# A change to a kernel

A Trainium2 kernel in Tile. Each change is traced through the code before it is run; then its result is given, and at the end why.

## The inputs

From the reference program:

~~~python
D_MODEL = 1024
BATCH = 1
SEQ = 512
DEPTH = 4
N_MIXERS = 3
RMS_EPS = 1e-6
LN_EPS = 1e-5
CONV_WIDTH = 3
SGU_CHUNK = 128
SGU_HALF = 2 * D_MODEL
SGU_GROUPS = 8
SGU_GROUP_DIM = SGU_HALF // SGU_GROUPS
RET_HEADS = 4
RET_QK_DIM = D_MODEL // RET_HEADS
RET_V_DIM = 2 * D_MODEL // RET_HEADS
RET_CHUNK = 128
ROPE_BASE = 10000.0
D_FF = -(-8 * D_MODEL // (3 * 256)) * 256
N_CONV = (DEPTH + 2) // 3
N_SGU = (DEPTH + 1) // 3
N_RET = DEPTH // 3
kernel_name = "hybrid_conv_sgu_retention_trunk"
_drawn_inputs = setup_inputs
def setup_inputs(seed: int = 0) -> dict:
    key = jax.random.key(seed)
    ks = jax.random.split(key, 20)
    f32 = jnp.float32
    nrm = lambda k, shape, scale: jax.random.normal(k, shape, f32) * scale
    D = D_MODEL
    return {
        "x": nrm(ks[0], (BATCH, SEQ, D), 1.0),
        "norm_mix_g": 1.0 + nrm(ks[1], (DEPTH, D), 0.01),
        "norm_ffn_g": 1.0 + nrm(ks[2], (DEPTH, D), 0.01),
        "final_norm_g": 1.0 + nrm(ks[3], (D,), 0.01),
        "conv_w_in": nrm(ks[4], (N_CONV, D, 3 * D), D ** -0.5),
        "conv_w": nrm(ks[5], (N_CONV, CONV_WIDTH, D), CONV_WIDTH ** -0.5),
        "conv_w_out": nrm(ks[6], (N_CONV, D, D), D ** -0.5),
        "sgu_w_in": nrm(ks[7], (N_SGU, D, 2 * SGU_HALF), D ** -0.5),
        "sgu_ln_g": 1.0 + nrm(ks[8], (N_SGU, SGU_HALF), 0.01),
        "sgu_ln_b": nrm(ks[9], (N_SGU, SGU_HALF), 0.01),
        "sgu_w_s": nrm(ks[10], (N_SGU, SGU_GROUPS, SGU_CHUNK, SGU_CHUNK), SGU_CHUNK ** -0.5),
        "sgu_b_s": 1.0 + nrm(ks[11], (N_SGU, SGU_GROUPS, SGU_CHUNK), 0.1),
        "sgu_w_out": nrm(ks[12], (N_SGU, SGU_HALF, D), SGU_HALF ** -0.5),
        "ret_w_in": nrm(ks[13], (N_RET, D, 6 * D), D ** -0.5),
        "ret_w_out": nrm(ks[14], (N_RET, 2 * D, D), (2 * D) ** -0.5),
        "ffn_w_gate": nrm(ks[15], (DEPTH, D, D_FF), D ** -0.5),
        "ffn_w_up": nrm(ks[16], (DEPTH, D, D_FF), D ** -0.5),
        "ffn_w_down": nrm(ks[17], (DEPTH, D_FF, D), D_FF ** -0.5),
    }
def setup_inputs(seed=0):
    import zlib
    import numpy as np
    out = dict(_drawn_inputs(seed))
    spreads = {}
    factors = {'norm_ffn_g': 4.336,
     'final_norm_g': 36.062,
     'sgu_ln_g': 64.0,
     'sgu_ln_b': 64.0,
     'sgu_b_s': 7.499}
    for name, (base, spread) in spreads.items():
        noise = np.random.default_rng([zlib.crc32(name.encode()), seed]).standard_normal(out[name].shape)
        drawn = base * np.exp(spread * noise) if base else spread * noise
        out[name] = __import__('jax').numpy.asarray(drawn.astype(out[name].dtype))
    for name, factor in factors.items():
        out[name] = (out[name] * factor).astype(out[name].dtype)
    return out
~~~

## The kernel

This version passes the check below.

~~~python
import math
from contextlib import ExitStack, contextmanager
from functools import partial
import numpy as np
import concourse.bacc as bacc
import concourse.bass as bass
import concourse.tile as tile
from concourse import mybir
from concourse.bass_utils import run_bass_kernel_spmd
F32 = mybir.dt.float32
F32R = mybir.dt.float32r
AF = mybir.ActivationFunctionType
ALU = mybir.AluOpType
PSUM = bass.MemoryType.PSUM
P = 128
D = 1024
T = 512
DEPTH = 4
NB = D // P
NT = T // P
FF = 2816
NF = FF // P
H = T // 2
FF_PARTS = ((0, 2), (2, 5), (5, 8), (8, 11))
SGU = 2048
GROUPS = 8
HEADS = 4
QK = 256
VD = 512
RMS_EPS = 1e-6
LN_EPS = 1e-5
LAG = 3
AHEAD = 4
class Kernel:
    def __init__(self, ctx, tc, a):
        self.tc, self.nc, self.a = tc, tc.nc, a
        pool = lambda name, bufs, **kw: ctx.enter_context(tc.tile_pool(name=name, bufs=bufs, **kw))
        self.const = pool("const", 1)
        self.xp = pool("xp", 1)
        self.opp = pool("opp", 16)
        self.raw = pool("raw", 4)
        self.wp = pool("wp", 4)
        self.tmp = pool("tmp", 3)
        self.mcp = pool("mcp", 4)
        self.small = pool("small", 1)
        self.mm = pool("mm", 6, space=PSUM)
        self.aux = pool("aux", 1, space=PSUM)
        self.rps = pool("rps", 1, space=PSUM)
        self.chunks, self.ready, self.next = [], {}, 0
        self.late = self.w7 = None
        self.held = []
    @contextmanager
    def dense(self):
        with (
            self.tc.tile_pool(name="w7", bufs=4, reuse_waits="tile") as self.w7,
            self.tc.tile_pool(name="sums", bufs=2, reuse_waits="tile") as self.sums,
            self.tc.tile_pool(name="hid", bufs=6, reuse_waits="tile") as self.hid,
        ):
            yield
        self.w7 = None
    @contextmanager
    def mixed(self):
        with self.tc.tile_pool(name="blk", bufs=29, reuse_waits="tile") as self.blk:
            yield
    def block(self, name, dt=F32):
        return self.blk.tile([P, T], dt, tag="blk", name=name)
    def pair(self, name, dt=F32R):
        return self.opp.tile([P, 2 * T], dt, tag="op", name=name)
    def temp(self, name, width=2 * T):
        return self.tmp.tile([P, width], F32, tag="tmp", name=name)
    def acc(self, name):
        return self.mm.tile([P, T], F32, tag="mm", name=name)
    def plan(self, src, nk, width):
        self.chunks.append((src, nk, width))
    def plan7(self, src):
        self.chunks.append((src, 0, 0))
    def prepare(self, i):
        nc = self.nc
        src, nk, width = self.chunks[i]
        if nk == 0:
            return self.prepare7(i)
        n = nk * width
        raw = self.raw.tile([P, n], F32, tag="raw", name=f"raw{i}")
        nc.sync.dma_start(raw, src)
        h = self.wp.tile([P, n], F32R, tag="h", name=f"wh{i}")
        nc.scalar.copy(h, raw)
        l = self.wp.tile([P, n], F32R, tag="l", name=f"wl{i}")
        nc.vector.tensor_sub(l, raw, h.bitcast(F32))
        return (h.rearrange("p (k m) -> p k m", k=nk), l.rearrange("p (k m) -> p k m", k=nk))
    def prepare7(self, i):
        nc = self.nc
        src = self.chunks[i][0]
        out = [[] for _ in range(8)]
        for half in range(2):
            raw = self.raw.tile([P, NB // 4, 4, P], F32, tag="raw", name=f"raw{i}{half}")
            nc.sync.dma_start(raw, src[half])
            sums = self.sums.tile([P, NB // 4, 4, P], F32, tag="sums", name=f"sums{i}{half}")
            a11, a12, a22, a21 = (raw[:, :, j] for j in range(4))
            s1, s2, s3, s4 = (sums[:, :, j] for j in range(4))
            nc.gpsimd.tensor_add(s1, a21, a22)
            nc.gpsimd.tensor_sub(s2, s1, a11)
            nc.gpsimd.tensor_sub(s4, a12, s2)
            nc.vector.tensor_sub(s3, a11, a21)
            for x, n, first, pool in ((raw, 3, 0, self.w7), (sums, 4, 3, self.wp)):
                h, l = (pool.tile([P, NB // 4, n, P], F32R, tag=part, name=f"w{part}{i}{half}{n}") for part in "hl")
                self.split(x[:, :, :n], h, l)
                for j in range(n):
                    out[first + j] += [(h[:, k, j], l[:, k, j]) for k in range(NB // 4)]
        return out
    def weights(self):
        i = self.next
        for j in range(i, min(i + AHEAD, len(self.chunks))):
            seven = self.chunks[j][1] == 0
            if j > i and seven and not self.w7:
                break
            if j not in self.ready:
                self.ready[j] = self.prepare(j)
            if j > i and seven:
                break
        self.next += 1
        return self.ready.pop(i)
    def split(self, src, h, l):
        self.nc.scalar.copy(h, src)
        self.nc.vector.tensor_sub(l, src, h.bitcast(F32))
    def split_block(self, src, name):
        h, l = self.block(name + "h", F32R), self.block(name + "l", F32R)
        self.split(src, h, l)
        return h, l
    def product(self, ps, terms, first=True, last=True, more=False):
        nc = self.nc
        seq = []
        for lh, ll, rh, rl in terms[:-1]:
            seq += [(lh, rh), (lh, rl)]
        seq += [(ll, rh) for lh, ll, rh, rl in terms[:-1]]
        lh, ll, rh, rl = terms[-1]
        seq += [(lh, rh), (lh, rl), (ll, rh)]
        for i, (x, y) in enumerate(seq):
            nc.tensor.matmul(
                ps, x, y, start=first and i == 0, stop=last and i == len(seq) - 1, skip_group_check=more
            )
    def columns(self, name, acts):
        ps = self.acc(name)
        nk = 0
        while nk < len(acts):
            h, l = self.weights()
            n = h.shape[1]
            self.product(
                ps,
                [(h[:, k], l[:, k], acts[nk + k][0], acts[nk + k][1]) for k in range(n)],
                nk == 0,
                nk + n == len(acts),
            )
            nk += n
        return ps
    def columns7(self, name, then, hold=False):
        nc = self.nc
        w = self.weights()
        c1, c5, c2 = (self.acc(name + n)[:, :H] for n in "152")
        m1, u2, m5 = (self.mcp.tile([P, H], F32, tag="mc", name=name + "m") for i in range(3))
        xs, xt = self.xs, self.xt
        def part(ps, slot, op, at, first):
            at = slice(at * H, (at + 1) * H)
            self.product(
                ps,
                [(*w[slot][k], o[0][:, at], o[1][:, at]) for k, o in enumerate(op)],
                first,
                more=not first,
            )
        part(c1, 0, xs, 1, True)
        nc.scalar.copy(m1, c1)
        part(c5, 3, xt, 0, True)
        nc.scalar.copy(m5, c5)
        self.finish(hold)
        y = self.temp(name + "y")
        part(c1, 4, xt, 1, False)
        nc.scalar.copy(u2, c1)
        part(c2, 1, xs, 3, True)
        nc.vector.tensor_add(y[:, H : 2 * H], c2, m1)
        part(c5, 6, xs, 2, False)
        nc.vector.tensor_add(y[:, :H], c5, u2)
        part(c1, 5, xt, 2, False)
        nc.vector.tensor_add(y[:, 2 * H : 3 * H], c1, m5)
        def end():
            part(c1, 2, xt, 3, False)
            self.held.append(partial(then, y, c1))
        self.late = end
    def finish(self, hold=False):
        end, self.late = self.late, None
        if end:
            end()
        if not hold:
            for then in self.held:
                then()
            self.held = []
    def rows(self, name, acts):
        out = [self.acc(f"{name}{c}") for c in range(NT)]
        nk = 0
        while nk < len(acts):
            h, l = self.weights()
            n = h.shape[1]
            for c in range(NT):
                t = slice(c * P, (c + 1) * P)
                self.product(
                    out[c],
                    [(acts[nk + k][0][:, t], acts[nk + k][1][:, t], h[:, k], l[:, k]) for k in range(n)],
                    nk == 0,
                    nk + n == len(acts),
                )
            nk += n
        return out
    def squares(self, src):
        nc = self.nc
        sq = self.temp("sq")
        nc.scalar.activation(sq, src, AF.Square)
        if self.sum is None:
            self.sum = self.small.tile([P, T], F32, tag="sum", name="sum", bufs=1)
            nc.gpsimd.tensor_scalar_add(sq[:, T:], sq[:, T:], RMS_EPS * D / P)
            nc.gpsimd.tensor_add(self.sum, sq[:, :T], sq[:, T:])
        else:
            nc.gpsimd.tensor_add(self.sum, self.sum, sq[:, :T])
            nc.gpsimd.tensor_add(self.sum, self.sum, sq[:, T:])
    def rsqrt(self, ps, out, t):
        nc = self.nc
        nc.scalar.sqrt(out, ps)
        nc.vector.reciprocal(out, out)
        nc.vector.tensor_mul(t, out, out)
        nc.vector.scalar_tensor_tensor(t, t, -0.5, ps, ALU.mult, ALU.mult)
        nc.vector.scalar_tensor_tensor(out, t, 1.5, out, ALU.add, ALU.mult)
    def scale_of(self, total, mean, r, t, parts=1):
        ps = self.aux.tile([P, T], F32, tag="aux", name="scale")
        self.tc.keep_in_program_order(self.nc.tensor.matmul(ps, mean, total, start=True, stop=True))
        for i in range(parts):
            s = slice(i * T // parts, (i + 1) * T // parts)
            self.rsqrt(ps[:, s], r[:, s], t[:, s])
        return r
    def scale_in_psum(self):
        t = self.hid.tile([P, 2 * T], F32, tag="hid", name="rs")
        r = self.scale_of(self.sum, self.mean_d, t[:, :T], t[:, T:])
        ps = self.rps.tile([P, T], F32, tag="r", name="rps")
        self.nc.scalar.copy(ps, r)
        r2 = self.small.tile([P, H], F32, tag="r2", name="r2")
        self.nc.vector.tensor_copy(r2, r[:, H:])
        return ps, r2
    def scale_of_tokens(self, total, name):
        nc = self.nc
        ps = self.aux.tile([P, NT], F32, tag="aux", name=name + "ps")
        for c in range(NT):
            nc.tensor.matmul(ps[:, c : c + 1], total[:, c * P : (c + 1) * P], self.mean_d[:, :1], start=True, stop=True)
        r = self.small.tile([P, NT], F32, tag="rtok", name=name)
        t = self.small.tile([P, NT], F32, tag="rt", name=name + "t")
        self.rsqrt(ps, r, t)
        return r
    def operand(self, k, g, seven):
        nc = self.nc
        x = self.x[k]
        h, l = self.pair(f"xh{k}"), self.pair(f"xl{k}")
        gm = lambda b: self.gain[:, g * NB + 2 * k + b : g * NB + 2 * k + b + 1]
        self.xs[k] = (h, l)
        for b in range(2):
            s = slice(b * T, (b + 1) * T)
            nc.scalar.mul(h[:, s], x[:, s], gm(b))
            nc.vector.scalar_tensor_tensor(l[:, s], x[:, s], gm(b), h[:, s].bitcast(F32), ALU.mult, ALU.subtract)
        if not seven:
            return
        xg, xt = self.temp("xg"), self.temp("xt")
        for b in range(2):
            s = slice(b * T, (b + 1) * T)
            nc.gpsimd.tensor_scalar(xg[:, s], x[:, s], gm(b), None, ALU.mult)
        q = lambda t, i: t[:, i * H : (i + 1) * H]
        b12, b11, b22, b21 = (q(xg, i) for i in range(4))
        t1, t2, t3, t4 = (q(xt, i) for i in range(4))
        nc.vector.tensor_sub(t1, b12, b11)
        nc.gpsimd.tensor_sub(t2, b22, t1)
        nc.vector.tensor_sub(t3, b22, b12)
        nc.gpsimd.tensor_sub(t4, b21, t2)
        th, tl = self.pair(f"th{k}"), self.pair(f"tl{k}")
        self.split(xt, th, tl)
        self.xt[k] = (th, tl)
    def blocks(self):
        return [(h[:, s], l[:, s]) for h, l in self.xs for s in (slice(0, T), slice(T, 2 * T))]
    def leave(self, acts, g, seven=False, final=True, midway=None):
        nc = self.nc
        if final:
            self.xs, self.xt, self.sum = [None] * (NB // 2), [None] * (NB // 2), None
        self.finish()
        for m in range(NB):
            ps = self.columns("out", acts)
            if midway and m == 2:
                midway()
            x = self.x[m // 2]
            s = slice(m % 2 * T, (m % 2 + 1) * T)
            nc.vector.tensor_add(x[:, s], ps, x[:, s])
            if final and m % 2:
                if g is not None:
                    self.operand(m // 2, g, seven)
                self.squares(x)
    def times(self, out, y, c, f):
        nc = self.nc
        n = 3 * H
        nc.vector.tensor_mul(out[:, :n], y[:, :n], f[:, :n])
        nc.vector.tensor_mul(out[:, n:], c, f[:, n:])
    def normed(self, y, c):
        nc = self.nc
        r, r2 = self.r
        nc.vector.tensor_mul(y[:, :T], y[:, :T], r)
        nc.vector.tensor_mul(y[:, T : T + H], y[:, T : T + H], r[:, :H])
        nc.vector.tensor_mul(y[:, T + H :], c, r2)
    def normed_again(self, y):
        y = y.rearrange("p (b t) -> p b t", b=2)
        self.nc.vector.tensor_mul(y, y, self.r[0].unsqueeze(1).broadcast_to([P, 2, T]))
    def ffn(self, i, g, seven):
        nc = self.nc
        self.r = before = None
        for lo, hi in FF_PARTS:
            hid = []
            gate = []
            def gated(y, c, gate=gate):
                if self.r is None:
                    self.r = self.scale_in_psum()
                self.normed(y, c)
                nc.scalar.activation(y, y, AF.Silu)
                self.normed_again(y)
                gate.append(y)
            def upped(y, c, gate=gate, hid=hid):
                self.times(y, y, c, gate.pop())
                h = self.hid.tile([P, 2 * T], F32R, tag="hid", name="hidh")
                l = self.hid.tile([P, 2 * T], F32R, tag="hid", name="hidl")
                self.split(y, h, l)
                hid.extend([(h[:, :T], l[:, :T]), (h[:, T:], l[:, T:])])
            for m in range(lo, hi):
                self.columns7("pg", gated)
                if before:
                    self.leave(before, g, seven, False)
                    before = None
                self.columns7("pu", upped, m == 0)
            before = hid
        self.finish()
        self.leave(hid, g, seven)
    def conv(self, j, g, seven):
        nc = self.nc
        self.r = None
        cw = self.conv_w
        acts, got = [], []
        def first(y, c):
            if self.r is None:
                self.r = self.scale_in_psum()
            self.normed(y, c)
            self.normed_again(y)
            got.append(y)
        def second(y, c):
            cz = got.pop()
            self.times(cz, y, c, cz)
            got.append((cz, y))
        def third(m, y, c):
            cz, o = got.pop()
            tap = lambda b, k: cw[:, (j * NB + 2 * m + b) * 3 + k : (j * NB + 2 * m + b) * 3 + k + 1]
            for b in range(2):
                s = b * T
                nc.scalar.mul(o[:, s : s + T], cz[:, s : s + T], tap(b, 2))
                for k in (1, 0):
                    d = 2 - k
                    nc.vector.scalar_tensor_tensor(
                        o[:, s + d : s + T], cz[:, s : s + T - d], tap(b, k), o[:, s + d : s + T], ALU.mult, ALU.add
                    )
            self.normed_again(o)
            self.times(y, y, c, o)
            h = self.hid.tile([P, 2 * T], F32R, tag="hid", name="yh")
            l = self.hid.tile([P, 2 * T], F32R, tag="hid", name="yl")
            self.split(y, h, l)
            acts.extend([(h[:, :T], l[:, :T]), (h[:, T:], l[:, T:])])
        for m in range(NB // 2):
            self.columns7("pc", first)
            self.columns7("pz", second, m == 0)
            self.columns7("pb", partial(third, m))
            if m == 1:
                self.leave(acts[:2], g, final=False)
        self.finish()
        self.leave(acts[2:], g, seven)
    def sgu(self, j, g, seven):
        nc, a = self.nc, self.a
        cg = SGU // T
        acts = self.blocks()
        v, rt = [], None
        stats = self.small.tile([P, NT, cg, 6], F32, tag="stats", name="stats")
        for q in range(cg):
            ps = self.rows("pv", acts)
            if rt is None:
                rt = self.scale_of_tokens(self.sum, "rt")
                r = self.scale_of(self.sum, self.mean_d, self.block("r"), self.temp("rs", T))
            v.append([])
            for c in range(NT):
                if c % 2 == 0:
                    two = self.pair("v", F32)
                t = two[:, c % 2 * T : (c % 2 + 1) * T]
                nc.scalar.activation(t, ps[c], AF.Gelu, scale=rt[:, c : c + 1])
                nc.vector.bn_stats(stats[:, c, q], t)
                v[q].append(t)
        mv = self.small.tile([P, NT, 2], F32, tag="mv", name="mv")
        for c in range(NT):
            nc.vector.bn_aggr(mv[:, c], stats[:, c])
        rstd = self.small.tile([P, NT], F32, tag="rstd", name="rstd")
        t = self.small.tile([P, NT], F32, tag="rt", name="rstdt")
        nc.vector.tensor_scalar(mv[:, :, 1], mv[:, :, 1], LN_EPS, None, ALU.add)
        self.rsqrt(mv[:, :, 1], rstd, t)
        def layer_norm(q):
            gb = self.temp("gb")
            lg, lb = gb[:, :T], gb[:, T:]
            s = slice(q * T, (q + 1) * T)
            nc.sync.dma_start(lg, a["sgu_ln_g"][j, s].partition_broadcast(P))
            nc.sync.dma_start(lb, a["sgu_ln_b"][j, s].partition_broadcast(P))
            for c in range(NT):
                t = v[q][c]
                nc.vector.tensor_scalar(t, t, mv[:, c, 0:1], rstd[:, c : c + 1], ALU.subtract, ALU.mult)
                nc.gpsimd.tensor_mul(t, t, lg)
                nc.vector.tensor_add(t, t, lb)
        ws, bs = [], []
        for k in range(2):
            w = self.block("ws")
            w4 = w.rearrange("p (g t) -> p g t", t=P)
            nc.sync.dma_start(w4, a["sgu_w_s"][j, :, 4 * k : 4 * k + 4, :])
            nc.gpsimd.affine_select(
                w4, w4, pattern=[[0, 4], [1, P]], compare_op=ALU.is_ge, fill=0.0, base=0, channel_multiplier=-1
            )
            ws.append(w)
            b = self.block("bs")
            nc.sync.dma_start(b, a["sgu_b_s"][j].rearrange("g t -> (g t)")[k * T : (k + 1) * T].partition_broadcast(P))
            bs.append(b)
        for half in range(2):
            us, u = [], []
            for n in range(NB + LAG):
                m = half * NB + n
                if n < NB:
                    ps = self.columns("pu", acts)
                    u.append(self.block("u"))
                    nc.vector.tensor_mul(u[n], ps, r)
                    nc.scalar.activation(u[n], u[n], AF.Gelu)
                if m % 4 == 0 and n < NB:
                    layer_norm(m // 4)
                if n < LAG:
                    continue
                m -= LAG
                grp = m * P // (SGU // GROUPS)
                at = slice((grp % 4) * P, (grp % 4 + 1) * P)
                col = slice((m % 4) * P, (m % 4 + 1) * P)
                ps = self.acc("ps")
                for c in range(NT):
                    nc.tensor.matmul(
                        ps[:, c * P : (c + 1) * P], v[m // 4][c][:, col], ws[grp // 4][:, at], start=True, stop=True
                    )
                s = self.temp("s", T)
                nc.vector.tensor_add(
                    s.rearrange("p (c t) -> p c t", c=NT),
                    ps.rearrange("p (c t) -> p c t", c=NT),
                    bs[grp // 4][:, at].unsqueeze(1).broadcast_to([P, NT, P]),
                )
                nc.vector.tensor_mul(s, s, u[n - LAG])
                us.append(self.split_block(s, "us"))
            self.leave(us, g, seven, half == 1)
    def retention(self, j, g, seven):
        nc, a = self.nc, self.a
        acts = self.blocks()
        cs = self.pair("cs", F32)
        cos, sin = cs[:, :T], cs[:, T:]
        rr = self.pair("rr", F32)
        nc.sync.dma_start(cos, a["cos"])
        nc.sync.dma_start(sin, a["sin"])
        mean_v = self.block("mean_v")[:, :P]
        nc.gpsimd.memset(mean_v, 1.0 / VD)
        r = rt = None
        y = []
        for hd in range(HEADS):
            rot = []
            for which in ("q", "k"):
                p1 = self.columns(which + "1", acts)
                if r is None:
                    r = self.scale_of(self.sum, self.mean_d, rr[:, :T], rr[:, T:])
                    rt = self.scale_of_tokens(self.sum, "rt")
                    nc.vector.tensor_mul(cos, cos, r)
                    nc.vector.tensor_mul(sin, sin, r)
                p2 = self.columns(which + "2", acts)
                t13, t24 = self.pair("t13", F32), self.temp("t24")
                t1, t3, t2, t4 = t13[:, :T], t13[:, T:], t24[:, :T], t24[:, T:]
                nc.vector.tensor_mul(t1, p1, cos)
                nc.vector.tensor_mul(t2, p2, sin)
                nc.vector.tensor_sub(t1, t1, t2)
                nc.vector.tensor_mul(t3, p2, cos)
                nc.vector.tensor_mul(t4, p1, sin)
                nc.vector.tensor_add(t3, t3, t4)
                h, l = self.pair(which + "h"), self.pair(which + "l")
                self.split(t13, h, l)
                rot.append([(t13[:, s], h[:, s], l[:, s]) for s in (slice(0, T), slice(T, 2 * T))])
            q, k = rot
            pv = self.rows("pv", acts)
            v = []
            for c in range(NT):
                t = self.block("v") if c == NT - 1 else self.temp("v", T)
                nc.scalar.mul(t, pv[c], rt[:, c : c + 1])
                v.append(t if c == NT - 1 else self.split_block(t, "v"))
            dec = self.block("dec")
            nc.sync.dma_start(dec, a["decay"][hd])
            sc = []
            for c in range(NT):
                n = T - c * P
                ps = self.acc("ps")
                key, qry = slice(c * P, (c + 1) * P), slice(c * P, T)
                if c < NT - 1:
                    self.product(
                        ps[:, :n],
                        [(k[b][1][:, key], k[b][2][:, key], q[b][1][:, qry], q[b][2][:, qry]) for b in range(2)],
                    )
                    t = self.temp("s", T)
                else:
                    for b in range(2):
                        nc.tensor.matmul(ps[:, :n], k[b][0][:, key], q[b][0][:, qry], start=b == 0, stop=b == 1)
                    t = self.block("s")
                nc.vector.tensor_mul(t[:, :n], ps[:, :n], dec[:, :n])
                if c < NT - 1:
                    h, l = self.block("sh", F32R), self.block("sl", F32R)
                    nc.scalar.copy(h[:, :n], t[:, :n])
                    nc.vector.tensor_sub(l[:, :n], t[:, :n], h[:, :n].bitcast(F32))
                    sc.append((h, l))
                else:
                    sc.append(t)
            gate = []
            for e in range(VD // P):
                gate.append(self.gate(acts, r))
                if e < VD // P - 2:
                    continue
                for f in range(3) if e == VD // P - 2 else [3]:
                    ps = self.acc("po")
                    col = slice(f * P, (f + 1) * P)
                    for c in range(NT - 1):
                        n = T - c * P
                        self.product(
                            ps[:, c * P :],
                            [(v[c][0][:, col], v[c][1][:, col], sc[c][0][:, :n], sc[c][1][:, :n])],
                            c == 0,
                            False,
                        )
                    nc.tensor.matmul(ps[:, T - P :], v[-1][:, col], sc[-1][:, :P], start=False, stop=True)
                    if f == 0:
                        osum = self.block("osum")
                        nc.scalar.activation(osum, ps, AF.Square)
                        nc.gpsimd.tensor_scalar_add(osum, osum, RMS_EPS * VD / P)
                    else:
                        sq = self.temp("osq", T)
                        nc.scalar.activation(sq, ps, AF.Square)
                        nc.gpsimd.tensor_add(osum, osum, sq)
                    nc.vector.tensor_mul(gate[f], ps, gate[f])
            ro = rr[:, T:]
            scale = partial(self.scale_of, osum, mean_v, ro, self.temp("rs", T))
            if y and hd < HEADS - 1:
                self.leave(y, g, seven, False, scale)
                y = []
            else:
                scale()
            for e in range(VD // P):
                nc.vector.tensor_mul(gate[e], gate[e], ro)
                y.append(self.split_block(gate[e], "y"))
        self.leave(y, g, seven)
    def gate(self, acts, r):
        ps = self.columns("pg", acts)
        t = self.block("gate")
        self.nc.vector.tensor_mul(t, ps, r)
        self.nc.scalar.activation(t, t, AF.Silu)
        return t
    def plan_down(self, i, lo, hi):
        for m in range(NB):
            self.plan(self.a["ffn_w_down"][i, m][:, 2 * lo * P : 2 * hi * P], 2 * (hi - lo), P)
    def run(self):
        nc, a = self.nc, self.a
        for i in range(DEPTH):
            j, kind = divmod(i, 3)
            if kind == 0:
                for pairs, lo, hi in (((0, 1), 0, 2), ((2, 3), 2, NB)):
                    for m in pairs:
                        for part in (1, 2, 0):
                            self.plan7(a["conv_w_in"][j, part * NB // 2 + m])
                    for m in range(NB):
                        self.plan(a["conv_w_out"][j, m][:, lo * P : hi * P], hi - lo, P)
            elif kind == 1:
                for q in range(4):
                    for c in range(4):
                        self.plan(a["sgu_w_v"][j, q, c], 2, T)
                for half in range(2):
                    for m in range(half * NB, half * NB + NB):
                        self.plan(a["sgu_w_u"][j, m], NB, P)
                    for m in range(NB):
                        self.plan(a["sgu_w_out"][j, m, half], NB, P)
            else:
                for hd in range(HEADS):
                    for base in (0, NB):
                        for b in range(2):
                            self.plan(a["ret_w_qk"][j, base + 2 * hd + b], NB, P)
                    for c in range(4):
                        self.plan(a["ret_w_v"][j, hd, c], 2, T)
                    for e in range(4):
                        self.plan(a["ret_w_g"][j, 4 * hd + e], NB, P)
                    if 0 < hd < HEADS - 1:
                        for m in range(NB):
                            self.plan(a["ret_w_out"][j, m][:, (hd - 1) * VD : hd * VD], VD // P, P)
                for m in range(NB):
                    self.plan(a["ret_w_out"][j, m][:, (HEADS - 2) * VD :], 2 * VD // P, P)
            for m in range(NF // 2):
                self.plan7(a["ffn_w_gate"][i, m])
                for lo, hi in FF_PARTS:
                    if hi == m:
                        self.plan_down(i, lo, hi)
                self.plan7(a["ffn_w_up"][i, m])
            self.plan_down(i, *FF_PARTS[-1])
        half = NB // 2
        self.x = [self.xp.tile([P, 2 * T], F32, name=f"x{k}") for k in range(half)]
        self.xs, self.xt, self.sum = [None] * half, [None] * half, None
        self.gain = self.const.tile([P, (2 * DEPTH + 1) * NB], F32, name="gain")
        self.conv_w = self.const.tile([P, 2 * NB * 3], F32, name="conv_w")
        for k in range(half):
            nc.scalar.dma_start(
                self.x[k].rearrange("p (b t) -> p b t", b=2),
                a["x"][2 * k * P : 2 * (k + 1) * P, :].rearrange("(b p) t -> p b t", b=2),
            )
            if k == 0:
                nc.scalar.dma_start(self.gain, a["gain"])
        nc.scalar.dma_start(self.conv_w, a["conv_w"])
        self.mean_d = self.const.tile([P, P], F32, name="mean_d")
        nc.gpsimd.memset(self.mean_d, 1.0 / D)
        for k in range(half):
            self.operand(k, 0, True)
        for k in range(half):
            self.squares(self.x[k])
        with self.dense():
            self.conv(0, 1, True)
            self.ffn(0, 2, False)
        with self.mixed():
            self.sgu(0, 3, True)
        with self.dense():
            self.ffn(1, 4, False)
        with self.mixed():
            self.retention(0, 5, True)
        with self.dense():
            self.ffn(2, 6, True)
            self.conv(1, 7, True)
            self.ffn(3, None, False)
        two = self.temp("r")
        r = self.scale_of(self.sum, self.mean_d, two[:, :T], two[:, T:], 2)
        for m in range(NB):
            gm = self.gain[:, 2 * DEPTH * NB + m : 2 * DEPTH * NB + m + 1]
            o = self.temp("fin", T)
            x = self.x[m // 2][:, m % 2 * T : (m % 2 + 1) * T]
            nc.vector.scalar_tensor_tensor(o, x, gm, r, ALU.mult, ALU.mult)
            nc.sync.dma_start(a["out"][m * P : (m + 1) * P, :], o)
def columns_by_two(w):
    n, k, m = w.shape
    w = w.reshape(n, 2, k // (4 * P), 2, P, m // (2 * P), 2, P).transpose(0, 5, 1, 4, 2, 6, 3, 7)
    return np.ascontiguousarray(w.reshape(n, m // (2 * P), 2, P, k // (4 * P), 4, P)[..., [0, 1, 3, 2], :])
def columns_first(w, parts=1):
    n, k, m = w.shape
    w = w.reshape(n, parts, k // P // parts, P, m // P, P).transpose(0, 4, 1, 3, 2, 5)
    w = w.reshape(n, m // P, parts, P, k // parts)
    return np.ascontiguousarray(w[:, :, 0] if parts == 1 else w)
def rows_first(w):
    n, k, m = w.shape
    w = w.reshape(n, k // (2 * P), 2, P, m // T, T).transpose(0, 4, 1, 3, 2, 5)
    return np.ascontiguousarray(w.reshape(n, m // T, k // (2 * P), P, 2 * T))
def tables():
    f = np.float32
    half = QK // 2
    inv = (f(10000.0) ** (-(np.arange(half, dtype=f) / f(half)))).astype(f)
    ang = np.arange(T, dtype=f)[None, :] * inv[:, None]
    lg = np.log(1.0 - 2.0 ** (-5.0 - np.arange(HEADS, dtype=np.float64)))
    diff = np.arange(T)[None, :] - np.arange(P)[:, None]
    dec = np.where(diff[None] >= 0, np.exp(np.maximum(diff, 0)[None] * lg[:, None, None]), 0.0) * QK**-0.5
    return np.cos(ang).astype(f), np.sin(ang).astype(f), dec.astype(f)
def by_partition(v):
    v = np.asarray(v)
    return np.ascontiguousarray(v.reshape(-1, P).T)
def kernel(**inputs):
    i = {k: np.asarray(v) for k, v in inputs.items()}
    cos, sin, dec = tables()
    gain = np.concatenate(
        [np.stack([i["norm_mix_g"], i["norm_ffn_g"]], 1).reshape(2 * DEPTH, D), i["final_norm_g"][None]]
    )
    cw = i["conv_w"].transpose(0, 2, 1).reshape(2, NB, P, 3).transpose(2, 0, 1, 3).reshape(P, -1)
    ret = i["ret_w_in"]
    arrays = {
        "x": np.ascontiguousarray(i["x"][0].T),
        "gain": by_partition(gain),
        "conv_w": np.ascontiguousarray(cw),
        "conv_w_in": columns_by_two(i["conv_w_in"]),
        "conv_w_out": columns_first(i["conv_w_out"]),
        "sgu_w_u": columns_first(i["sgu_w_in"][:, :, :SGU]),
        "sgu_w_v": rows_first(i["sgu_w_in"][:, :, SGU:]),
        "sgu_ln_g": i["sgu_ln_g"],
        "sgu_ln_b": i["sgu_ln_b"],
        "sgu_w_s": np.ascontiguousarray(i["sgu_w_s"].transpose(0, 3, 1, 2)),
        "sgu_b_s": i["sgu_b_s"],
        "sgu_w_out": columns_first(i["sgu_w_out"], 2),
        "ret_w_qk": columns_first(ret[:, :, : 2 * D]),
        "ret_w_v": rows_first(ret[:, :, 2 * D : 4 * D]),
        "ret_w_g": columns_first(ret[:, :, 4 * D :]),
        "ret_w_out": columns_first(i["ret_w_out"]),
        "ffn_w_gate": columns_by_two(i["ffn_w_gate"]),
        "ffn_w_up": columns_by_two(i["ffn_w_up"]),
        "ffn_w_down": columns_first(i["ffn_w_down"]),
        "cos": cos,
        "sin": sin,
        "decay": dec,
    }
    nc = bacc.Bacc("TRN2", target_bir_lowering=False, num_devices=1)
    aps, feed = {}, {}
    for name, v in arrays.items():
        feed[f"in_{name}"] = v
        aps[name] = nc.dram_tensor(f"in_{name}", v.shape, mybir.dt.from_np(v.dtype), kind="ExternalInput").ap()
    aps["out"] = nc.dram_tensor("out", (D, T), F32, kind="ExternalOutput").ap()
    with tile.TileContext(nc) as tc, ExitStack() as ctx:
        Kernel(ctx, tc, aps).run()
    res = run_bass_kernel_spmd(nc, [feed], core_ids=[0])
    return np.ascontiguousarray(np.asarray(res.results[0]["out"]).T)[None]
~~~

## The check

Each version is built for the chip and then run in the instruction-level simulator with its race detector on. The run must end, and the outputs must be finite and agree with the reference within bounds. A version can fail by a data race, a semaphore race, a deadlock, NaN or inf, wrong values, a read of memory that it has not written, or a refusal by the build. The simulator fills memory that was never written with NaN and refuses most reads of bytes that still belong to an earlier tile. Tile gives a tile its slot at its first write; tiles of one tag take their slots in the order in which the code first writes them, while other ready work may be reordered; a deadlock over slots is found when the kernel is built.

## Change 1, to the kernel above

~~~diff
--- before.py
+++ after.py
@@ -72,8 +72,8 @@
         return self.mm.tile([P, T], F32, tag="mm", name=name)
     def plan(self, src, nk, width):
         self.chunks.append((src, nk, width))
-    def plan7(self, src):
-        self.chunks.append((src, 0, 0))
+    def plan7(self, src, plain=False):
+        self.chunks.append((src, 0, plain))
     def prepare(self, i):
         nc = self.nc
         src, nk, width = self.chunks[i]
@@ -89,11 +89,17 @@
         return (h.rearrange("p (k m) -> p k m", k=nk), l.rearrange("p (k m) -> p k m", k=nk))
     def prepare7(self, i):
         nc = self.nc
-        src = self.chunks[i][0]
+        src, _, plain = self.chunks[i]
         out = [[] for _ in range(8)]
         for half in range(2):
             raw = self.raw.tile([P, NB // 4, 4, P], F32, tag="raw", name=f"raw{i}{half}")
             nc.sync.dma_start(raw, src[half])
+            if plain:
+                h, l = (self.wp.tile([P, NB // 4, 4, P], F32R, tag=part, name=f"w{part}{i}{half}") for part in "hl")
+                self.split(raw, h, l)
+                for j in range(4):
+                    out[j] += [(h[:, k, j], l[:, k, j]) for k in range(NB // 4)]
+                continue
             sums = self.sums.tile([P, NB // 4, 4, P], F32, tag="sums", name=f"sums{i}{half}")
             a11, a12, a22, a21 = (raw[:, :, j] for j in range(4))
             s1, s2, s3, s4 = (sums[:, :, j] for j in range(4))
@@ -184,6 +190,22 @@
             part(c1, 2, xt, 3, False)
             self.held.append(partial(then, y, c1))
         self.late = end
+    def columns4(self, name, then, hold=False):
+        nc = self.nc
+        w = self.weights()
+        self.finish(hold)
+        out = []
+        for even, odd in ((0, 1), (3, 2)):
+            ps = self.acc(name)
+            terms = []
+            for k, (h, l) in enumerate(self.xs):
+                terms += [(*w[even][k], h[:, :T], l[:, :T]), (*w[odd][k], h[:, T:], l[:, T:])]
+            self.product(ps, terms)
+            out.append(ps)
+        y = self.temp(name + "y")
+        nc.scalar.copy(y[:, :T], out[0])
+        nc.scalar.copy(y[:, T : T + H], out[1][:, :H])
+        self.held.append(partial(then, y, out[1][:, H:]))
     def finish(self, hold=False):
         end, self.late = self.late, None
         if end:
@@ -219,6 +241,17 @@
         else:
             nc.gpsimd.tensor_add(self.sum, self.sum, sq[:, :T])
             nc.gpsimd.tensor_add(self.sum, self.sum, sq[:, T:])
+    def last_squares(self, m, src):
+        nc = self.nc
+        sq = self.temp("sq", T)
+        nc.scalar.activation(sq, src, AF.Square)
+        if m == 0:
+            self.sum = self.small.tile([P, T], F32, tag="sum", name="sum")
+            nc.gpsimd.tensor_scalar_add(self.sum, sq, RMS_EPS * D / P)
+        elif m < NB - 1:
+            nc.gpsimd.tensor_add(self.sum, self.sum, sq)
+        else:
+            self.last = sq
     def rsqrt(self, ps, out, t):
         nc = self.nc
         nc.scalar.sqrt(out, ps)
@@ -253,19 +286,27 @@
     def operand(self, k, g, seven):
         nc = self.nc
         x = self.x[k]
-        h, l = self.pair(f"xh{k}"), self.pair(f"xl{k}")
-        gm = lambda b: self.gain[:, g * NB + 2 * k + b : g * NB + 2 * k + b + 1]
-        self.xs[k] = (h, l)
+        h, l = self.xs[k] = self.pair(f"xh{k}"), self.pair(f"xl{k}")
+        if seven:
+            xg = self.gained(k, g)
+            self.split(xg, h, l)
+            self.operand_sums(k, xg)
+            return
+        for b in range(2):
+            s, gm = slice(b * T, (b + 1) * T), self.gain_of(g, 2 * k + b)
+            nc.scalar.mul(h[:, s], x[:, s], gm)
+            nc.vector.scalar_tensor_tensor(l[:, s], x[:, s], gm, h[:, s].bitcast(F32), ALU.mult, ALU.subtract)
+    def gain_of(self, g, m):
+        return self.gain[:, g * NB + m : g * NB + m + 1]
+    def gained(self, k, g):
+        xg = self.temp("xg")
         for b in range(2):
             s = slice(b * T, (b + 1) * T)
-            nc.scalar.mul(h[:, s], x[:, s], gm(b))
-            nc.vector.scalar_tensor_tensor(l[:, s], x[:, s], gm(b), h[:, s].bitcast(F32), ALU.mult, ALU.subtract)
-        if not seven:
-            return
-        xg, xt = self.temp("xg"), self.temp("xt")
-        for b in range(2):
-            s = slice(b * T, (b + 1) * T)
-            nc.gpsimd.tensor_scalar(xg[:, s], x[:, s], gm(b), None, ALU.mult)
+            self.nc.scalar.mul(xg[:, s], self.x[k][:, s], self.gain_of(g, 2 * k + b))
+        return xg
+    def operand_sums(self, k, xg):
+        nc = self.nc
+        xt = self.temp("xt")
         q = lambda t, i: t[:, i * H : (i + 1) * H]
         b12, b11, b22, b21 = (q(xg, i) for i in range(4))
         t1, t2, t3, t4 = (q(xt, i) for i in range(4))
@@ -273,9 +314,8 @@
         nc.gpsimd.tensor_sub(t2, b22, t1)
         nc.vector.tensor_sub(t3, b22, b12)
         nc.gpsimd.tensor_sub(t4, b21, t2)
-        th, tl = self.pair(f"th{k}"), self.pair(f"tl{k}")
+        th, tl = self.xt[k] = self.pair(f"th{k}"), self.pair(f"tl{k}")
         self.split(xt, th, tl)
-        self.xt[k] = (th, tl)
     def blocks(self):
         return [(h[:, s], l[:, s]) for h, l in self.xs for s in (slice(0, T), slice(T, 2 * T))]
     def leave(self, acts, g, seven=False, final=True, midway=None):
@@ -290,9 +330,10 @@
             x = self.x[m // 2]
             s = slice(m % 2 * T, (m % 2 + 1) * T)
             nc.vector.tensor_add(x[:, s], ps, x[:, s])
-            if final and m % 2:
-                if g is not None:
-                    self.operand(m // 2, g, seven)
+            if final and g is None:
+                self.last_squares(m, x[:, s])
+            elif final and m % 2:
+                self.operand(m // 2, g, seven)
                 self.squares(x)
     def times(self, out, y, c, f):
         nc = self.nc
@@ -336,7 +377,7 @@
             before = hid
         self.finish()
         self.leave(hid, g, seven)
-    def conv(self, j, g, seven):
+    def conv(self, j, g, seven, start=False):
         nc = self.nc
         self.r = None
         cw = self.conv_w
@@ -369,9 +410,17 @@
             self.split(y, h, l)
             acts.extend([(h[:, :T], l[:, :T]), (h[:, T:], l[:, T:])])
         for m in range(NB // 2):
-            self.columns7("pc", first)
-            self.columns7("pz", second, m == 0)
-            self.columns7("pb", partial(third, m))
+            if start and m == 0:
+                self.columns4("pc", first)
+                self.columns4("pz", second, True)
+                for k in range(NB // 2):
+                    self.operand_sums(k, self.gained(k, 0))
+                for k in range(NB // 2):
+                    self.squares(self.x[k])
+            else:
+                self.columns7("pc", first)
+                self.columns7("pz", second, m == 0)
+            self.columns7("pb", partial(third, m), start and m == 0)
             if m == 1:
                 self.leave(acts[:2], g, final=False)
         self.finish()
@@ -575,7 +624,7 @@
                 for pairs, lo, hi in (((0, 1), 0, 2), ((2, 3), 2, NB)):
                     for m in pairs:
                         for part in (1, 2, 0):
-                            self.plan7(a["conv_w_in"][j, part * NB // 2 + m])
+                            self.plan7(a["conv_w_in"][j, part * NB // 2 + m], i == m == 0 and part > 0)
                     for m in range(NB):
                         self.plan(a["conv_w_out"][j, m][:, lo * P : hi * P], hi - lo, P)
             elif kind == 1:
@@ -614,21 +663,19 @@
         self.gain = self.const.tile([P, (2 * DEPTH + 1) * NB], F32, name="gain")
         self.conv_w = self.const.tile([P, 2 * NB * 3], F32, name="conv_w")
         for k in range(half):
-            nc.scalar.dma_start(
+            nc.sync.dma_start(
                 self.x[k].rearrange("p (b t) -> p b t", b=2),
                 a["x"][2 * k * P : 2 * (k + 1) * P, :].rearrange("(b p) t -> p b t", b=2),
             )
             if k == 0:
-                nc.scalar.dma_start(self.gain, a["gain"])
-        nc.scalar.dma_start(self.conv_w, a["conv_w"])
+                nc.sync.dma_start(self.gain, a["gain"])
+                self.ready[0] = self.prepare(0)
+            self.operand(k, 0, False)
+        nc.sync.dma_start(self.conv_w, a["conv_w"])
         self.mean_d = self.const.tile([P, P], F32, name="mean_d")
         nc.gpsimd.memset(self.mean_d, 1.0 / D)
-        for k in range(half):
-            self.operand(k, 0, True)
-        for k in range(half):
-            self.squares(self.x[k])
         with self.dense():
-            self.conv(0, 1, True)
+            self.conv(0, 1, True, True)
             self.ffn(0, 2, False)
         with self.mixed():
             self.sgu(0, 3, True)
@@ -640,13 +687,23 @@
             self.ffn(2, 6, True)
             self.conv(1, 7, True)
             self.ffn(3, None, False)
+        ps = self.aux.tile([P, T], F32, tag="aux", name="scale")
+        nc.tensor.matmul(ps, self.mean_d, self.sum, start=True, stop=False)
+        nc.tensor.matmul(ps, self.mean_d, self.last, start=False, stop=True)
         two = self.temp("r")
-        r = self.scale_of(self.sum, self.mean_d, two[:, :T], two[:, T:], 2)
+        r, t = two[:, :T], two[:, T:]
+        for s in (slice(0, H), slice(H, T)):
+            self.rsqrt(ps[:, s], r[:, s], t[:, s])
         for m in range(NB):
-            gm = self.gain[:, 2 * DEPTH * NB + m : 2 * DEPTH * NB + m + 1]
-            o = self.temp("fin", T)
-            x = self.x[m // 2][:, m % 2 * T : (m % 2 + 1) * T]
-            nc.vector.scalar_tensor_tensor(o, x, gm, r, ALU.mult, ALU.mult)
+            if m % 2 == 0:
+                two = self.pair("fin", F32)
+            s = slice(m % 2 * T, (m % 2 + 1) * T)
+            o, x, gm = two[:, s], self.x[m // 2][:, s], self.gain_of(2 * DEPTH, m)
+            if m in (1, 4):
+                nc.scalar.mul(o, x, gm)
+                nc.gpsimd.tensor_mul(o, o, r)
+            else:
+                nc.vector.scalar_tensor_tensor(o, x, gm, r, ALU.mult, ALU.mult)
             nc.sync.dma_start(a["out"][m * P : (m + 1) * P, :], o)
 def columns_by_two(w):
     n, k, m = w.shape
~~~

### Trace

**Step 1. The hunks in order.**
- `plan7(src, plain=False)`: the third field of a chunk becomes `plain`.
- `prepare7`: a plain branch takes `h`/`l` tiles [P,2,4,P] F32R (4 KiB) from `self.wp`, with no `sums` or `w7` tile.
- `columns4`: new; two `mm` banks, one `tmp` tile `y`, one entry in `self.held`.
- `last_squares`: a half-width `tmp` tile per block, tag `sum`, and `self.last`.
- `operand` is split into `gain_of`, `gained` (a `tmp` tile `xg`) and `operand_sums` (a `tmp` tile `xt`, pairs `th`/`tl` in tag `op`).
- `leave`: the `g is None` case uses `last_squares`.
- `conv`: with `start` and `m == 0`, two `columns4` calls, then the operand sums and squares, then `columns7("pb", ..., True)`.
- `run`: plain flags, loads on the sync queue, early `prepare(0)`, `operand(k, 0, False)`, a final sum by two matmuls, output tiles in tag `op`, two of them finished on GpSimd.

**Step 2. Which chunks are plain, and do the slots match?** `i == m == 0 and part > 0` holds for parts 1 and 2 of m=0, planned in the order (1, 2, 0). Chunks 0 and 1 are plain and chunk 2 is not. The trips of `conv` at m=0 are `columns4`, `columns4`, `columns7`, which take chunks 0, 1, 2. The forms agree. `prepare` reads `nk == 0` first, so `width` being a boolean is never used.

**Step 3. Can `prepare(0)` run before `dense()`?** It uses `self.raw` and `self.wp` only, because the plain branch ends with `continue` before `self.sums`. Both pools are opened in `__init__`. Two `h` and two `l` tiles take two of the four slots of each tag.

**Step 4. Weight slots at the first calls.** `weights()` with i=0 finds chunk 0 ready, prepares chunk 1 (the other two `h` and `l` slots) and breaks, since chunk 1 is seven-like. With i=1 it prepares chunk 2, whose two `sums` splits in `wp` take chunk 0's slots. The readers of chunk 0 are the matmuls of the first `columns4`, already written in the code and dependent only on `xs`. No cycle arises here.

**Step 5. The arithmetic of `columns4`.** The raw order is a11, a12, a22, a21, with the first index being the row half of K. The pair (0, 3) multiplies `h[:, :T]` for output blocks one and two respectively, and (1, 2) multiplies the other half. In `columns_by_two` the axes before reordering are (k-part, m-part). `operand_sums` names the quarters of `xg` b12, b11, b22, b21, so the first block of the pair is row one of B. In `columns7`, the passing products pair slot 0 (a11) with `xs` quarter 1 (b11) and slot 1 (a12) with quarter 3 (b21). Slot 0 with the first block and slot 1 with the second therefore give the first output row; slots 3 (a21) and 2 (a22) give the second. `((0, 1), (3, 2))` matches. Output columns run b12, b11 in natural token order, and `y` with `c` hold 3H plus H, as `normed` expects.

**Step 6. PSUM banks.** The two `columns4` calls take four `mm` tiles. Each `out[0]` is freed by the copy into `y`; each `out[1]` stays until its callback. Two held banks plus the three of `columns7("pb")` make five of six.

**Step 7. Pool `tmp`: how many tiles live at once?** The pool is `self.tmp = pool("tmp", 3)`, and `temp` always uses `tag="tmp"`. No hunk alters either. Walk the first trip of `conv(0, 1, True, True)`:

- `columns4("pc", first)`: `finish(False)` finds nothing. `y = self.temp("pcy")` is first written by `nc.scalar.copy(y[:, :T], out[0])`. This is slot 1. `held = [first]`.
- `columns4("pz", second, True)`: `finish(True)` skips the callbacks because of `if not hold`. `pzy` is slot 2. `held = [first, second]`.
- `self.gained(0, 0)`: `xg` is first written by `scalar.mul`. This is slot 3.
- `operand_sums(0, xg)`: `xt = self.temp("xt")` is first written by `nc.vector.tensor_sub(t1, b12, b11)`. This is a fourth tile.

**Step 8. Can any of the three be released before `xt` needs its slot?** `xg` has readers `tensor_sub(t1, b12, b11)`, `tensor_sub(t2, b22, t1)` and so on. The first of these is the very instruction that writes `xt`, so `xg` cannot be freed first.

`pcy` is read by `first` (`normed(y, c)`) and then by `second` and `third`, since `got` carries it on. `pzy` is read by `second` and `third`. None of these callbacks has been issued: `columns7("pb", ..., start and m == 0)` also passes `hold=True`, so they run only at m=1 in `columns7("pc", first)`.

**Step 9. Could reordering let the callbacks run early?** The callback `first` executes `self.r = self.scale_in_psum()`, which reads `self.sum`. That sum is produced by `self.squares(self.x[k])`, whose `sq = self.temp("sq")` is another `tmp` tile, written after every `xg` and `xt`. Tiles of one tag receive slots in code order, so `sq` follows `xt`. The chain is: `xt` waits for `pcy` or `pzy`; those wait for `normed`; `normed` waits for `r`, which waits for `sum`, which waits for `sq`, which queues behind `xt`. It closes on itself whatever engine order is chosen.

**Step 10. Did the previous version have the same load?** There the operands and squares were all issued before `conv`, with no held `y`. At m=0 the second `columns7` held one callback, and the third ran `first` and `second` before taking its own `y`. The most it kept was `pcy`, `pzy` and `pby`, which is exactly three. The change puts `xg` and `xt` beside two held tiles, which needs four.

**Step 11. Remaining places, briefly.** Tag `op`: eight `xh`/`xl` plus eight `th`/`tl` fill sixteen slots. The final two matmuls use `start=True, stop=False` then `False, True` on one bank with nothing between them, which is a proper accumulation group by the Trainium skill's PSUM page. `self.last` stays in a `tmp` slot with two others left. The GpSimd `tensor_mul(o, o, r)` has only SBUF operands. In the `g is None` leave, `m == 0` writes `self.sum` before any add. No trace-time refusal is visible ahead of scheduling.

**Step 12. Weighing.** The slot cycle in `tmp` holds on every schedule and is met while the kernel is built, before any simulated value exists. No other fault was found that would come earlier. The forecast is a deadlock over the three `tmp` slots at the first `xt`.

Verdict before the run: it deadlocks (chance of passing: 3 in 100).

### Result

The version deadlocked.

~~~text
DeadlockException: Deadlock detected!
Tile wh403_482 (needed by I-484, InstTensorCopy from kernel.py::129) is waiting for a slot of tag 'h' of pool 'w7' (bufs=4); all of that tag's slots are held by wh203_219, wh213_234, wh303_367, wh313_382.
Tile xt_298 (needed by I-299, InstTensorTensor from kernel.py::313) is waiting for a slot of tag 'tmp' of pool 'tmp' (bufs=3); all of that tag's slots are held by pcy_209, pzy_292, xg_295.
Tile raw6_764 (needed by I-765, InstDMACopy from kernel.py::84) is waiting for a slot of tag 'raw' of pool 'raw' (bufs=4); all of that tag's slots are held by raw40_475, raw41_490, raw50_633, raw51_648.
Tile wh404_486 (needed by I-488, InstTensorCopy from kernel.py::129) is waiting for a slot of tag 'h' of pool 'wp' (bufs=4); all of that tag's slots are held by wh204_223, wh214_238, wh304_371, wh314_386.
Tile sums50_635 (needed by I-636, InstTensorTensor from kernel.py::106) is waiting for a slot of tag 'sums' of pool 'sums' (bufs=2); all of that tag's slots are held by sums40_477, sums41_492.
If the tiles on a line above must be live at the same time, raise bufs= for their tag or give some of them another tag.
  line 771, in kernel: with tile.TileContext(nc) as tc, ExitStack() as ctx:
~~~

## Trying a fix

Steps 7 to 9 found this. The message's `tmp` line is their cycle: `xt_298` waits while `pcy_209`, `pzy_292` and `xg_295` hold all 3 slots. The stalled `h`, `raw` and `sums` tiles queue behind it. The start-up `xg` and `xt` need other storage; `hid` is idle then.

~~~diff
--- before.py
+++ after.py
@@ -299,13 +299,15 @@
     def gain_of(self, g, m):
         return self.gain[:, g * NB + m : g * NB + m + 1]
-    def gained(self, k, g):
-        xg = self.temp("xg")
+    def spare(self, name):
+        return self.hid.tile([P, 2 * T], F32, tag="hid", name=name)
+    def gained(self, k, g, make=None):
+        xg = (make or self.temp)("xg")
         for b in range(2):
             s = slice(b * T, (b + 1) * T)
             self.nc.scalar.mul(xg[:, s], self.x[k][:, s], self.gain_of(g, 2 * k + b))
         return xg
-    def operand_sums(self, k, xg):
-        nc = self.nc
-        xt = self.temp("xt")
+    def operand_sums(self, k, xg, make=None):
+        nc = self.nc
+        xt = (make or self.temp)("xt")
         q = lambda t, i: t[:, i * H : (i + 1) * H]
         b12, b11, b22, b21 = (q(xg, i) for i in range(4))
@@ -415,5 +417,5 @@
                 self.columns4("pz", second, True)
                 for k in range(NB // 2):
-                    self.operand_sums(k, self.gained(k, 0))
+                    self.operand_sums(k, self.gained(k, 0, self.spare), self.spare)
                 for k in range(NB // 2):
                     self.squares(self.x[k])
~~~

With `xg` and `xt` in `hid`, two held tiles leave one `tmp` slot for each `sq` in turn and then `pby`. The eight start-up tiles rotate through six `hid` slots, each ending at its split without needing a callback. Later calls keep `tmp`, and no pool grows. PSUM peaks at five held or active banks before `finish` frees some. The remaining risk is a fault hidden behind the deadlock, perhaps in the new ending; it looks small. Chance of passing: 88 in 100.

The patched version passed the check.

The run confirms that `xg` and `xt` in `hid` end the cycle; the patched version was not run on a chip. The patch cures the fault for the check and keeps the late operand sums. Two held tiles still leave one `tmp` slot, so the four `sq` tiles pass through it in turn. The forecast's "each ending at its split" is false of `xg`: at the start its last reader is `nc.gpsimd.tensor_sub(t4, b21, t2)`; `xt` ends at its split.

## Why change 1 failed

The deciding rule comes from the check's statement: a tag's slots go to tiles in the code order of their first writes, so a held callback cannot free a slot for a waiting tile if the callback itself needs a tile of that tag that is first written later than the waiting one. Before the change, the operands and squares were issued ahead of `conv`, while no `y` was held, and that protected these lines.

On a chip. The build stops while the instructions are being ordered, so no program exists and nothing reaches a chip.

The trace in hindsight. The forecast of a deadlock was right, and steps 7 to 9 decided it.

Step 5 is false in "with the first index being the row half of K": the transpose `(0, 5, 1, 4, 2, 6, 3, 7)` puts the m-part before the k-part, so the first index is the output half, a12 being output half one with K half two. For the same reason "the axes before reordering are (k-part, m-part)" holds only before that transpose; where `[0, 1, 3, 2]` is applied the order is (m-part, k-part). The pairing `((0, 1), (3, 2))` is still right.

Step 10's count of three in the earlier kernel recounts correctly. Step 6's five of six banks also holds. No second fault showed. The passing run of the patched version shows that, with the arithmetic of `columns4` and the final two matmuls in place, the outputs agree with the reference within the bounds in the simulator.

To carry over. When a change postpones callbacks past code that takes more tiles of the same tag, count the tiles that the postponed callbacks hold together with the new ones, and check whether those callbacks depend on a later tile of that tag.
